# A change to a kernel

A Trainium2 kernel in Tile. Each change is traced through the code before it is run; then its result is given, and at the end why.

## The inputs

From the reference program:

~~~python
D_MODEL = 1024
BATCH = 1
SEQ = 1024
DEPTH = 1
M_HEADS = 4
M_QK = 128
M_V = 256
M_CHUNK = 128
A_HEADS = 8
A_DH = 64
A_DV = 2 * A_DH
Q_BLOCK = 128
ROPE_THETA = 10000.0
D_FF = 2816
CONV_W = 3
EPS = 1e-6
M_QK_W = M_HEADS * M_QK
M_V_W = M_HEADS * M_V
N_GATE = 4 * M_HEADS
A_QK_W = A_HEADS * 2 * A_DH
A_V_W = A_HEADS * A_DV
SPLITS = (M_QK_W, M_QK_W, M_V_W, M_V_W, N_GATE, A_QK_W, A_QK_W, A_V_W, D_MODEL, D_MODEL)
D_IN = sum(SPLITS)
kernel_name = "hybrid_mlstm_diffattn_convffn_encoder"
_first_inputs = setup_inputs
_narrow_inputs = setup_inputs
~~~

The reference program's inputs, by name, type and shape:

~~~text
x: float32 [1, 1024, 1024]
norm1: float32 [1, 1024]
w_in: float32 [1, 1024, 8208]
gate_bias: float32 [1, 16]
m_out_norm: float32 [1, 1024]
q_norm: float32 [1, 64]
k_norm: float32 [1, 64]
lam_q1: float32 [1, 64]
lam_k1: float32 [1, 64]
lam_q2: float32 [1, 64]
lam_k2: float32 [1, 64]
a_out_norm: float32 [1, 128]
p_a: float32 [1, 1024, 1024]
p_b: float32 [1, 1024, 1024]
w_o: float32 [1, 1024, 1024]
norm2: float32 [1, 1024]
w_up: float32 [1, 1024, 5632]
conv_w: float32 [1, 3, 1, 5632]
conv_b: float32 [1, 5632]
w_down: float32 [1, 2816, 1024]
~~~

## The kernel

This version passes the check below. Parts that the changes do not touch are left out, as marked.

~~~python
from contextlib import ExitStack
import numpy as np
import concourse.bass as bass
import concourse.tile as tile
from concourse import mybir
from concourse.masks import make_identity
from concourse._compat import with_exitstack
F32 = mybir.dt.float32
F32R = mybir.dt.float32r
AF = mybir.ActivationFunctionType
ALU = mybir.AluOpType
AX = mybir.AxisListType
PSUM = bass.MemoryType.PSUM
DRAM = bass.MemoryType.DRAM
P = 128
S = 1024
D = 1024
KT = D // P
NB = S // P
MH, MQK, MV = 4, 128, 256
AH, DH, DV = 8, 64, 128
DFF = 2816
NFF = DFF // P
EPS = 1e-6
LAM_INIT = 0.2
O_MQ, O_MK, O_MV, O_MO, O_MG = 0, 512, 1024, 2048, 3072
O_AQ, O_AK, O_AV, O_GA, O_GB = 3088, 4112, 5136, 6160, 7184
NEG = -1.0e30
MG = 4
NW = 4
NR = 1
HAG = ()
HAN = 4
PA = (0, 0, 0, 0, 0, 0, 1, 1)
PAW = 2
NH = 4
PRO = 4
LAST = (2, 2, 2, 2, 0, 0, 0, 0)
TURN0 = {1: (0,), 2: (2, 3)}
TURN1 = {1: (1,)}
def bc(ap, shape):
    return ap.broadcast_to(shape)
class Kern:
    def __init__(self, nc, tc, ctx, I):
        self.nc, self.tc, self.I = nc, tc, I
        self.wp = ctx.enter_context(tc.tile_pool(name="wp", bufs=1))
        self.cp = ctx.enter_context(tc.tile_pool(name="cp", bufs=1))
        self.dr = ctx.enter_context(tc.tile_pool(name="dr", bufs=1, space=DRAM))
        self.n = 0
        self.gst, self.ng, self.ny = {}, 0, 0
    def nm(self, s):
        self.n += 1
        return f"{s}_{self.n}"
    def psum(self, ctx, small, nbig=2):
        self.nbig = nbig
        self.pp = ctx.enter_context(self.tc.tile_pool(name=self.nm("pp"), bufs=1, space=PSUM, reuse_waits="tile"))
        self.sm = small
    def big(self, dt=F32):
        return self.pp.tile([P, 1024], dt, tag="big", bufs=self.nbig, name=self.nm("big"))
    def small(self, dt=F32, tag="sm"):
        return self.pp.tile([P, 512], dt, tag=tag, bufs=self.sm[tag], name=self.nm(tag))
    def split(self, hi, lo, src, lo_eng=None):
        self.nc.scalar.copy(hi, src)
        (lo_eng or self.nc.vector).tensor_tensor(lo, src, hi.bitcast(F32), op=ALU.subtract)
    def wgran(self, loads, lo_eng=None):
        nc = self.nc
        raw = self.wp.tile([P, 1024], F32, tag="wraw", bufs=NR, name=self.nm("wraw"))
        for view, src in loads:
            nc.sync.dma_start(view(raw), src)
        hi = self.wp.tile([P, 1024], F32R, tag="whi", bufs=NH, name=self.nm("whi"))
        lo = self.wp.tile([P, 1024], F32R, tag="wlo", bufs=NW, name=self.nm("wlo"))
        self.split(hi, lo, raw, lo_eng)
        return hi, lo
    def load_w(self, srcs, lo_eng=None):
        w = Weights(self, srcs, lo_eng)
        for g in range(2):
            w.load(g)
            w.make(g)
        return w
    def mm3(self, ps, a, b, start, stop, again=False):
        mm = self.nc.tensor.matmul
        mm(ps, a[0], b[0], start=start, stop=False, skip_group_check=again)
        mm(ps, a[0], b[1], start=False, stop=False, skip_group_check=again)
        mm(ps, a[1], b[0], start=False, stop=stop, skip_group_check=again)
    def proj_cm(self, ps, w, c0, x, half):
        for _ in self.proj_cm_g(ps, w, c0, x, half):
            pass
    def proj_cm_g(self, ps, w, c0, x, half):
        t = slice(half * 512, half * 512 + 512)
        for k in range(KT):
            wh, wl = w(k)
            self.mm3(ps, (wh[:, c0:c0 + P], wl[:, c0:c0 + P]),
                     (x[0][k][:, t], x[1][k][:, t]), k == 0, k == KT - 1)
            if k % 2 == 1:
                yield
    def proj_tm(self, ps, w, x, blk):
        for _ in self.proj_tm_g(ps, w, x, blk):
            pass
    def proj_tm_g(self, ps, w, x, blk):
        t = slice(blk * P, blk * P + P)
        for k in range(KT):
            self.mm3(ps, (x[0][k][:, t], x[1][k][:, t]), w(k), k == 0, k == KT - 1)
            if k % 4 == 3:
                yield
    def gate_w(self, gg):
        if gg not in self.gst and gg < 8:
            self.gst[gg] = self.load_w(self.gate_src(gg))
    def gate_src(self, gg):
        off = (O_GA, O_GB)[gg // 4] + (gg % 4) * 256
        return [self.I["w_in"][0][:, off:off + 256]]
    def gates(self, count, pool, ahead=False):
        for _ in range(count):
# ... lines 113 to 122 left out
            tg = pool.tile([P, 512], F32, tag="raw", bufs=2, name=self.nm("tg"))
            self.nc.scalar.activation(tg, ps, AF.Tanh, scale=0.5)
            self.nc.sync.dma_start(self.sig_d[gidx][m * P:(m + 1) * P, half * 512:half * 512 + 512], tg)
    def load_ha(self, rtile):
        self.ha = ([], [])
        for k in range(KT):
            self.ha[0].append(self.xs("hah", F32R))
            self.ha[1].append(self.xs("hal", F32R))
            raw = rtile(k)
            self.nc.sync.dma_start(raw, self.ha_d[k * P:(k + 1) * P, :])
            self.split(self.ha[0][k], self.ha[1][k], raw, self.nc.gpsimd if k in HAG else None)
    def early_ya(self, tg, wide):
        m = self.ny
        self.ny += 1
# ... lines 137 to 139 left out
        ps = self.big() if wide else None
        for half in range(2):
# ... lines 142 to 146 left out
class Weights:
    def __init__(self, K, srcs, lo_eng=None):
        self.K, self.srcs, self.lo_eng = K, srcs, lo_eng
        self.raw, self.gr = None, []
    def load(self, g):
        K = self.K
        self.raw = K.wp.tile([P, 1024], F32, tag="wraw", bufs=NR, name=K.nm("wraw"))
        off = 0
        for s in self.srcs:
            n = s.shape[-1]
            K.nc.sync.dma_start(self.raw.rearrange("p (k c) -> p k c", k=4)[:, :, off:off + n],
                                s[g * 512:(g + 1) * 512].rearrange("(k p) c -> p k c", p=P))
            off += n
    def make(self, g, after=None):
        K = self.K
        hi = K.wp.tile([P, 1024], F32R, tag="whi", bufs=NH, name=K.nm("whi"))
        lo = K.wp.tile([P, 1024], F32R, tag="wlo", bufs=NW, name=K.nm("wlo"))
        if after is None:
            K.split(hi, lo, self.raw, self.lo_eng)
        else:
            with K.tc.issue_after(after):
                K.split(hi, lo, self.raw, self.lo_eng)
        self.gr.append((hi.rearrange("p (k c) -> p k c", k=4), lo.rearrange("p (k c) -> p k c", k=4)))
    def __call__(self, k):
        h, l = self.gr[k // 4]
        return h[:, k % 4], l[:, k % 4]
def rstd_pow(K, out, ss, n, scr, width):
    K.nc.vector.tensor_scalar(scr, ss, 1.0 / n, EPS, op0=ALU.mult, op1=ALU.add)
    K.nc.gpsimd.tensor_tensor(out, scr, K.mhalf[:scr.shape[0], :width], op=ALU.pow)
def norm_transpose(K, xb, xT, gain, tmp, half, dst, psf):
    nc = K.nc
    xs = []
    for b4 in range(4):
        x = xb(half * 4 + b4)
        ss = tmp.tile([P, 2], F32, tag="nss", bufs=8, name=K.nm("nss"))
        junk, o = dst(x)
        nc.scalar.activation(junk, x, AF.Square, accum_out=ss[:, 0:1])
        r = tmp.tile([P, 1], F32, tag="nr", bufs=8, name=K.nm("nr"))
# ... lines 185 to 189 left out
        ps = psf(k)
        for b4 in range(4):
# ... lines 192 to 195 left out
def mlstm(K, xn, g1, gate_bias, ha_d):
    nc, tc, I = K.nc, K.tc, K.I
    w_in = I["w_in"][0]
    V, G, A, T = nc.vector, nc.gpsimd, nc.scalar, nc.tensor
    R = 36
    with tc.tile_pool(name="ml", bufs=1, reuse_waits="tile") as mp, ExitStack() as es:
        K.psum(es, {"pj": 2, "cr": 4}, 1)
        def row(tag="rA", bufs=None):
            return mp.tile([R, 1024], F32, tag="r4", bufs=9, name=K.nm("row"))
        def c8(name):
            return mp.tile([R, 8], F32, tag=name, name=name)
        mom = K.cp.tile([P, 8], F32, tag="mom", name="mom")
        nc.sync.dma_start(mom, I["m_out_norm"][0].rearrange("(k p) -> p k", p=P))
        V.tensor_scalar(mom, mom, 0.5, None, op0=ALU.mult)
        xv = I["x"][0]
        def load_x(half):
            r = []
            for b4 in range(4):
                blk = half * 4 + b4
                t = mp.tile([P, 1024], F32, tag="r4", bufs=9, name=K.nm("x"))
                nc.sync.dma_start(t, xv[blk * P:(blk + 1) * P, :])
                r.append(t)
            return r
        def norm(xs, half):
            norm_transpose(K, lambda blk: xs[blk % 4], xn, g1, mp, half,
                           lambda x: (K.big(), x), lambda k: K.small(tag="cr"))
        def project(h, first=False):
# ... lines 223 to 227 left out
            qT = mp.tile([P, 1024], F32, tag="qT", bufs=2, name=K.nm("qT"))
            kT = mp.tile([P, 1024], F32, tag="kT", bufs=1, name=K.nm("kT"))
            va = mp.tile([P, 8, MV + 1], F32, tag="va", bufs=2, name=K.nm("va"))
# ... lines 231 to 248 left out
            kt = mp.tile([P, 8, P], F32, tag="kt", bufs=2, name=K.nm("kt"))
# ... lines 250 to 257 left out
        graw = mp.tile([P, 8, 16], F32, tag="graw", name="graw")
        nc.sync.dma_start(graw, w_in[:, O_MG:O_MG + 16].rearrange("(k p) c -> p k c", p=P))
        gwh = K.wp.tile([P, 8, P], F32R, tag="whi", bufs=NH, name="gwh")
        gwl = K.wp.tile([P, 8, P], F32R, tag="wlo", bufs=NW, name="gwl")
        G.memset(gwh.bitcast(F32), 0.0)
        G.memset(gwl.bitcast(F32), 0.0)
        rb = mp.tile([R, 2], F32, tag="rb", name="rb")
# ... lines 265 to 273 left out
        for half in range(2):
# ... lines 275 to 279 left out
        def ch(r):
            return r.rearrange("p (c l) -> p c l", l=P)
        FW, BW = slice(0, 4), slice(32, 36)
# ... lines 283 to 285 left out
        for rows, pos in ((FW, 0), (BW, P - 1)):
# ... lines 287 to 290 left out
        A.activation(e, e, AF.Exp, scale=-1.0)
        A.activation(e, e, AF.Ln, bias=1.0)
        V.scalar_tensor_tensor(gf, gf, 0.0, e, op0=ALU.min, op1=ALU.subtract)
# ... lines 294 to 297 left out
        for t_ in (g, me, mn, mpv):
            G.memset(t_, 0.0)
        def scan(dst, a_, b_, rows, n, rev, op0, op1, init):
            s = slice(n - 1, None, -1) if rev else slice(0, n)
            V.tensor_tensor_scan(dst[rows, s], a_[rows, s], b_[rows, s], init, op0=op0, op1=op1)
        for rows, rev in ((FW, False), (BW, True)):
            scan(b, rst, gf, rows, 1024, rev, ALU.mult, ALU.add, 0.0)
        V.tensor_tensor(gi, gi, b, op=ALU.subtract)
        c = gi
        for rows, rev in ((FW, False), (BW, True)):
            scan(M, rneg, c, rows, 1024, rev, ALU.add, ALU.max, NEG)
        for rows, pos in ((FW, P - 1), (BW, 0)):
            V.tensor_copy(g[rows].rearrange("p (c o) -> p c o", o=1), ch(b)[rows, :, pos:pos + 1])
            V.tensor_copy(me[rows].rearrange("p (c o) -> p c o", o=1), ch(M)[rows, :, pos:pos + 1])
        V.tensor_tensor(ml, g, me, op=ALU.add)
        for rows, rev in ((FW, False), (BW, True)):
# ... lines 314 to 317 left out
        V.tensor_tensor(gm, g, mn, op=ALU.subtract)
        V.tensor_tensor(a1, gm, mpv, op=ALU.add)
        A.activation(a1, a1, AF.Exp)
        def b8(t_):
            return bc(t_.rearrange("p (c o) -> p c o", o=1), [R, 8, P])
        nu = M
        V.tensor_tensor(ch(nu), ch(M), b8(mpv), op=ALU.max)
        u_d = K.dr.tile([R, 1024], F32, tag="u_d", name="u_d")
        iw_d = K.dr.tile([R, 1024], F32, tag="iw_d", name="iw_d")
        a1_d = K.dr.tile([R, 8], F32, tag="a1_d", name="a1_d")
# ... lines 328 to 331 left out
        V.tensor_tensor(ch(iw), b8(mpv), ch(nu), op=ALU.subtract)
        A.activation(iw, iw, AF.Exp)
        G.dma_start(iw_d, iw)
        V.tensor_tensor(e2, b, nu, op=ALU.add)
        A.activation(e2, e2, AF.Exp, scale=-1.0)
        V.tensor_tensor(ch(e1), ch(c), b8(gm), op=ALU.add)
        A.activation(e1, e1, AF.Exp)
        cols = []
        for nme, r_ in (("cT", c), ("e1T", e1), ("e2T", e2)):
# ... lines 341 to 343 left out
            t_ = mp.tile([P, 8, R], F32, tag=nme, name=nme)
# ... lines 345 to 347 left out
        a1b = mp.tile([P, 2, 32], F32, tag="a1b", name="a1b")
# ... lines 349 to 351 left out
        def ogate(h):
            wo = K.load_w([w_in[:, O_MO + h * MV:O_MO + (h + 1) * MV]])
            t1 = mp.tile([P, 2, 1024], F32, tag="t1", bufs=1, name=K.nm("t1"))
            for cb in range(2):
                for half in range(2):
                    ps = K.small(tag="pj")
                    K.proj_cm(ps, wo, cb * P, xn, half)
                    A.activation(t1[:, cb, half * 512:half * 512 + 512], ps, AF.Tanh, scale=0.5)
            return t1
        def core(h, qT, kT, kt, va):
# ... lines 362 to 366 left out
            for d in range(2):
                rr = 32 * d + h
                pm = mp.tile([P, 1024], F32, tag="r4", bufs=9, name=K.nm("pm"))
# ... lines 370 to 377 left out
                qs = mp.tile([P, 1024], F32, tag="r4", bufs=9, name=K.nm("qs"))
                G.dma_start(qs, bc(iw_d[rr:rr + 1, :], [P, 1024]))
                G.tensor_tensor(qs, qT, qs, op=ALU.mult)
                kw = mp.tile([P, 8, P], F32, tag="r4", bufs=9, name=K.nm("kw"))
                V.tensor_tensor(kw, kt, bc(e1T[:, :, rr:rr + 1], [P, 8, P]), op=ALU.mult)
                dirs.append([pm, qs, kw, None])
            hs = mp.tile([P, 8, MV], F32, tag="hs", bufs=1, name=K.nm("hs"))
            junk = mp.tile([P, MV], F32, tag="mjunk", bufs=1, name=K.nm("mjunk"))
            for i in range(8):
                for d in range(2):
# ... lines 388 to 395 left out
                    if i < 7:
                        kv = K.small(tag="cr")
                        T.matmul(kv[:, :MV + 1], kw[:, j, :], va[:, j, :], start=True, stop=True)
                        Cn = mp.tile([P, MV + 1], F32, tag="C", bufs=4, name=K.nm("C"))
# ... lines 400 to 405 left out
                    dn = mp.tile([P, 2], F32, tag="dn", bufs=4, name=K.nm("dn"))
# ... lines 407 to 414 left out
                if i >= 4:
                    ss = mp.tile([P, 6], F32, tag="mss", bufs=4, name=K.nm("mss"))
# ... lines 417 to 422 left out
        def finish(h, hs, t1):
            for cb in range(2):
                for half in range(2):
                    t = slice(half * 512, half * 512 + 512)
                    ps = K.small(tag="cr")
                    for j in range(4):
                        T.transpose(ps[:, j * P:(j + 1) * P], hs[:, half * 4 + j, cb * P:(cb + 1) * P], K.ident)
                    V.tensor_scalar(t1[:, cb, t], t1[:, cb, t], 1.0, mom[:, 2 * h + cb:2 * h + cb + 1],
                                    op0=ALU.add, op1=ALU.mult)
                    V.tensor_tensor(t1[:, cb, t], t1[:, cb, t], ps, op=ALU.mult)
                nc.sync.dma_start(ha_d[(2 * h + cb) * P:(2 * h + cb + 1) * P, :], t1[:, cb, :])
# ... lines 434 to 442 left out
def attention(K, xn, hb_d):
    nc, tc, I = K.nc, K.tc, K.I
    w_in = I["w_in"][0]
    V, G, A, T = nc.vector, nc.gpsimd, nc.scalar, nc.tensor
    with tc.tile_pool(name="at", bufs=1, reuse_waits="tile") as ap, ExitStack() as es:
        K.psum(es, {"pj": 1, "po": 1, "pt": 2})
        aon = ap.tile([P, 1], F32, tag="aon", name="aon")
        nc.sync.dma_start(aon, I["a_out_norm"][0].rearrange("(p o) -> p o", o=1))
        V.tensor_scalar(aon, aon, 1.0 - LAM_INIT, None, op0=ALU.mult)
        lq = ap.tile([P, 4, DH], F32, tag="gq", name="lq")
        for j, nme in enumerate(("lam_q1", "lam_k1", "lam_q2", "lam_k2")):
            nc.sync.dma_start(lq[:, j, :], bc(I[nme], [P, DH]))
        lam = ap.tile([P, 4], F32, tag="lam", name="lam")
# ... lines 456 to 461 left out
        cos = ap.tile([P, 8, 32], F32, tag="cos", name="cos")
        sin = ap.tile([P, 8, 32], F32, tag="sin", name="sin")
        nc.sync.dma_start(cos, I["rope_cos"].rearrange("(b p) f -> p b f", p=P))
        nc.sync.dma_start(sin, I["rope_sin"].rearrange("(b p) f -> p b f", p=P))
        gq = ap.tile([P, 2, 2, DH], F32, tag="gq", name="gq")
# ... lines 467 to 473 left out
        QD, TD = 3, 2
        def later(n, f):
            pend.append([n, f])
        def tick():
            for p in list(pend):
                p[0] -= 1
                if p[0] <= 0:
                    pend.remove(p)
                    p[1]()
        def flush():
            while pend:
                tick()
        def src_v(hp):
            return [w_in[:, O_AV + hp * 256:O_AV + hp * 256 + 256]]
        def src_qk(h):
            return [w_in[:, O_AQ + h * 128:O_AQ + h * 128 + 128], w_in[:, O_AK + h * 128:O_AK + h * 128 + 128]]
        def load_v(hp, w=None):
            o = Obj()
            o.w = w or K.load_w(src_v(hp), G)
            o.v = [(ap.tile([P, 8, DV], F32R, tag="vh", bufs=3, name=K.nm("vh")),
                    ap.tile([P, 8, DV], F32R, tag="vl", bufs=3, name=K.nm("vl"))) for _ in range(2)]
            return o
        def v_piece(o, bp, tag="pj"):
            ps = K.small(tag=tag)
            for j in range(2):
                yield from K.proj_tm_g(ps[:, j * 256:(j + 1) * 256], o.w, xn, bp * 2 + j)
            raw = ap.tile([P, 512], F32, tag="raw", bufs=2, name=K.nm("raw"))
            A.copy(raw, ps)
            p3 = raw.rearrange("p (j v) -> p j v", j=2)
            for hh in range(2):
                t = slice(bp * 2, bp * 2 + 2)
                K.split(o.v[hh][0][:, t, :], o.v[hh][1][:, t, :], p3[:, :, hh * DV:(hh + 1) * DV])
        def load_qk(h, w=None):
            o = Obj()
            o.w = w or K.load_w(src_qk(h), G)
            o.q, o.k, o.st = [], [], {}
            return o
        def qk_piece(o, bp, tag="pj"):
# ... lines 512 to 514 left out
            raw = ap.tile([P, 512], F32, tag="raw", bufs=2, name=K.nm("raw"))
            A.copy(raw, ps)
            sq = ap.tile([P, 512], F32, tag="sq", bufs=1, name=K.nm("sq"))
# ... lines 518 to 521 left out
            ss = ap.tile([P, 24], F32, tag="qss", bufs=2, name=K.nm("qss"))
# ... lines 523 to 527 left out
            later(QD, lambda: qk_rope(o, bp, raw, sq, ss))
        def v4(t_):
            return t_.rearrange("p (b g f) -> p b g f", b=2, g=8)
        def v5(t_):
            return t_.rearrange("p (b g h f) -> p b g h f", b=2, g=4, h=2)
        def qk_rope(o, bp, m1, m2, ss):
# ... lines 534 to 540 left out
            st = ap.tile([P, 2, 8, DH], F32R, tag="st", bufs=2, name=K.nm("st"))
# ... lines 542 to 547 left out
        def qk_turn(o, bp):
# ... lines 549 to 551 left out
            q_ = ap.tile([P, 2, 256], F32R, tag="qst", bufs=5, name=K.nm("qst"))
            if bp % 2 == 0:
                o.k.append(ap.tile([P, 2, 2, 512], F32R, tag="kst", bufs=3, name=K.nm("kst")))
# ... lines 555 to 571 left out
        def soft(o, st, j):
            t = slice(j * P, (j + 1) * P)
            if j == 0:
                st.inv = ap.tile([P, 8], F32, tag="inv", bufs=3, name=K.nm("inv"))
            sm = ap.tile([P, 8], F32, tag="smx", bufs=3, name=K.nm("smx"))
# ... lines 577 to 583 left out
            for c_ in range(2):
                sp = sps[c_]
                V.tensor_reduce(sm[:, c_:c_ + 1], sp, op=ALU.max, axis=AX.X, negate=True)
                p_ = ap.tile([P, 1024], F32, tag=f"p{c_}", bufs=3 - 2 * c_, name=K.nm("p"))
# ... lines 588 to 594 left out
        def step(h, qp):
            st = Obj()
            st.h, st.qp, st.w = h, qp, []
            st.inv = None
            return st
        def av(st, hook):
# ... lines 601 to 604 left out
            def turn(kp):
                pt = K.small(tag="pt")
                for kk in range(2):
                    for j in range(2):
                        kb = kp * 2 + kk
                        T.transpose(pt[:, kk * 256 + j * P:kk * 256 + (j + 1) * P], st.w[j][:, kb * P:(kb + 1) * P], K.ident)
                wh = ap.tile([P, 512], F32R, tag="wTh", bufs=3, name=K.nm("wTh"))
                wl = ap.tile([P, 512], F32R, tag="wTl", bufs=3, name=K.nm("wTl"))
                K.split(wh, wl, pt)
                wT.append((wh, wl))
# ... lines 615 to 627 left out
            st.og = ap.tile([P, 256], F32, tag="og", bufs=2, name=K.nm("og"))
            A.copy(st.og, po)
            st.po = po
        def tail1(st):
            po, inv = st.po, st.inv
            for j in range(2):
                T.transpose(po[:, j * P:(j + 1) * P], st.og[:, j * P:(j + 1) * P], K.ident)
            for j in range(2):
                A.activation(st.og[:, j * P:(j + 1) * P], po[:, j * P:(j + 1) * P], AF.Square, accum_out=inv[:, 2 + j:3 + j])
            for j in range(2):
                V.scalar_tensor_tensor(inv[:, 4 + j:5 + j], inv[:, 2 + j:3 + j], inv[:, j:j + 1], inv[:, j:j + 1], op0=ALU.mult, op1=ALU.mult)
            rstd_pow(K, inv[:, 2:4], inv[:, 4:6], DV, inv[:, 6:8], 2)
        def tail2(st):
            po, inv = st.po, st.inv
            for j in range(2):
                t = slice(j * P, (j + 1) * P)
                V.tensor_scalar(st.og[:, t], po[:, t], inv[:, 2 + j:3 + j], inv[:, j:j + 1], op0=ALU.mult, op1=ALU.mult)
            for j in range(2):
                t = slice(j * P, (j + 1) * P)
                T.transpose(po[:, t], st.og[:, t], K.ident)
            oT = ap.tile([P, 256], F32, tag="oT", bufs=1, name=K.nm("oT"))
            A.activation(oT, po, AF.Copy, scale=aon)
            nc.sync.dma_start(hb_d[st.h * DV:(st.h + 1) * DV, st.qp * 256:st.qp * 256 + 256], oT)
        def run(g):
            for _ in g:
                tick()
        def both(g1, g2):
            live = [g1, g2]
            while live:
                for g in list(live):
                    if next(g, live) is live:
                        live.remove(g)
                    elif g is g2:
                        tick()
        on = vn = None
        wts = [None, None]
        def is_v(h):
            return h % 2 == 1 and h + 1 < AH
        def vtile():
            tag = ("vh", "vl")[K.ny % 2]
            t = ap.tile([P, 8, DV], F32R, tag=tag, bufs=3, name=K.nm("ya"))
            return t.bitcast(F32).rearrange("p k c -> p (k c)")
        def rtile(k):
            t = ap.tile([P, 8, DV], F32, tag=("vh", "vl")[k % 2], bufs=3, name=K.nm("hraw"))
            return t.rearrange("p k c -> p (k c)")
# ... lines 673 to 728 left out
        on = load_qk(1)
# ... lines 730 to 752 left out
        for _ in range(PAW):
            run(K.early_ya(vtile(), True))
        tail2(steps[-1])
def merge_ffn(K, ha_d, hb_d, out):
    nc, tc, I = K.nc, K.tc, K.I
    V, G, A, T = nc.vector, nc.gpsimd, nc.scalar, nc.tensor
    with tc.tile_pool(name="mf", bufs=1, reuse_waits="tile") as fp, ExitStack() as es:
        K.psum(es, {"sm": 4})
        bufs = {"wk": 2, "B": 16, "acc": 8}
        def g4(name, dt=F32, tag="A"):
            if tag == "A":
                return K.xs(name, dt)
            return fp.tile([P, 1024], dt, tag=tag, bufs=bufs[tag], name=K.nm(name))
        def h2(name, tag):
            return [g4(name + "h", F32R, tag) for _ in range(KT)], [g4(name + "l", F32R, tag) for _ in range(KT)]
        ya = [g4("ya", tag="acc") for _ in range(KT)]
# ... lines 769 to 771 left out
        def load_hb():
            k = len(hb[0])
            raw = g4("hraw", tag="wk")
            G.dma_start(raw, hb_d[k * P:(k + 1) * P, :])
            hb[0].append(g4("hbh", F32R, "B"))
            hb[1].append(g4("hbl", F32R, "B"))
            K.split(hb[0][k], hb[1][k], raw)
        y = None
        for gidx, (hx, pname) in enumerate(((K.ha, "p_a"), (hb, "p_b"))):
            if gidx == 1:
                while len(hb[0]) < KT:
                    load_hb()
                y = h2("y", "A")
            for cg in range(4):
                if gidx == 0 and K.ny >= 2 * cg + 2:
                    continue
                w = K.load_w([I[pname][0][:, cg * 256:cg * 256 + 256]])
                for cb in range(2):
# ... lines 790 to 794 left out
                    for half in range(2):
# ... lines 796 to 798 left out
                        if gidx == 0:
                            if len(hb[0]) < KT:
                                load_hb()
                            V.scalar_tensor_tensor(ya[m][:, t], tg[:, t], 1.0, ps, op0=ALU.add, op1=ALU.mult)
                        else:
                            V.scalar_tensor_tensor(tg[:, t], tg[:, t], 1.0, ps, op0=ALU.add, op1=ALU.mult)
                            V.tensor_tensor(tg[:, t], tg[:, t], ya[m][:, t], op=ALU.add)
                            K.split(y[0][m][:, t], y[1][m][:, t], tg[:, t])
        xv = I["x"][0]
        acc = []
        for blk in range(NB):
            a_ = g4("x1", tag="acc")
            nc.sync.dma_start(a_, xv[blk * P:(blk + 1) * P, :])
            acc.append(a_)
        g2 = fp.tile([P, KT], F32, tag="g2", name="g2")
        nc.sync.dma_start(g2, I["norm2"][0].rearrange("(k p) -> p k", p=P))
        pw = []
        def pair(k):
            if k % 2 == 0:
                pw.append(K.big())
            return pw[-1][:, k % 2 * 512:k % 2 * 512 + 512]
        def wo_piece(w, cg, b0):
            ps = K.small()
            for j in range(2):
                K.proj_tm(ps[:, j * 256:(j + 1) * 256], w, y, b0 + j)
            for j in range(2):
                a_ = acc[b0 + j][:, cg * 256:cg * 256 + 256]
                V.scalar_tensor_tensor(a_, ps[:, j * 256:(j + 1) * 256], 0.5, a_, op0=ALU.mult, op1=ALU.add)
        def wo(cg):
            return K.load_w([I["w_o"][0][:, cg * 256:cg * 256 + 256]])
# ... lines 829 to 833 left out
        up = Up(K, g4, acc, g2, fp)
        for i in range(2):
            for bp in range(2):
                wo_piece(ws[i], 2 + i, bp * 2)
        up.norm0([g4("nxs", tag="wk") for _ in range(2)] + [g4("nxs", tag="B") for _ in range(2)], pair)
        for i in range(2):
            for bp in range(2):
                wo_piece(ws[i], 2 + i, 4 + bp * 2)
        es.close()
        K.psum(es, {"sm": 8}, 0)
        up.run()
        down(K, g4, up, out)
class Up:
    def __init__(self, K, g4, acc, g2, fp):
        self.K, self.g4, self.acc, self.g2 = K, g4, acc, g2
        self.I = K.I
        nc = K.nc
        self.cw = fp.tile([P, 3, 44], F32, tag="cw", name="cw")
        self.cb = fp.tile([P, 44], F32, tag="cb", name="cb")
# ... lines 853 to 855 left out
        self.x1_d = K.dr.tile([S, D], F32, tag="x1_d", name="x1_d")
        self.h_d = K.dr.tile([DFF, S], F32, tag="h_d", name="h_d")
        self.A = {}
        self.fp = fp
    def block(self, name, kk, tag):
        if kk % 2 == 0:
            self.A.setdefault(name, []).append([self.g4("A" + name, F32R, tag) for _ in range(2)])
        h, l = self.A[name][kk // 2]
        t = slice(kk % 2 * 512, kk % 2 * 512 + 512)
        return h[:, t], l[:, t]
    def rows(self, half, scr):
        K, nc = self.K, self.K.nc
        out = []
        for b4 in range(4):
            blk = half * 4 + b4
            x, o = self.acc[blk], scr[b4]
            nc.gpsimd.dma_start(self.x1_d[blk * P:(blk + 1) * P, :], x)
            ss = self.fp.tile([P, 2], F32, tag="nss", bufs=8, name=K.nm("nss"))
            nc.scalar.activation(o, x, AF.Square, accum_out=ss[:, 0:1])
            r = self.fp.tile([P, 1], F32, tag="nr", bufs=8, name=K.nm("nr"))
            rstd_pow(K, r, ss[:, 0:1], D, ss[:, 1:2], 1)
            nc.vector.tensor_scalar(o, x, r, None, op0=ALU.mult)
            out.append(o)
        return out
    def turn(self, xs, k, ps):
        for b4 in range(4):
            self.K.nc.tensor.transpose(ps[:, b4 * P:(b4 + 1) * P], xs[b4][:, k * P:(k + 1) * P], self.K.ident)
    def norm0(self, scr, psf):
        nc, G, V = self.K.nc, self.K.nc.gpsimd, self.K.nc.vector
        xs = self.rows(0, scr)
        self.f = []
        for kk in range(4):
            f = self.g4("f", tag="B")
            for i, name in enumerate(("11", "12")):
                k = kk + 4 * i
                ps = psf(2 * kk + i)
                self.turn(xs, k, ps)
                h, l = self.block(name, kk, "B")
                t = slice(i * 512, i * 512 + 512)
                nc.scalar.activation(h, ps, AF.Copy, scale=self.g2[:, k:k + 1])
                V.tensor_scalar(f[:, t], ps, self.g2[:, k:k + 1], None, op0=ALU.mult)
                G.tensor_tensor(l, f[:, t], h.bitcast(F32), op=ALU.subtract)
            self.f.append(f)
    def norm1(self):
        K, nc, G, V = self.K, self.K.nc, self.K.nc.gpsimd, self.K.nc.vector
        xs = self.rows(1, [self.g4("nxs") for _ in range(4)])
        f2s = []
        def turns(kk):
            f2 = self.g4("f2", tag="wk")
            f2s.append(f2)
            for i in range(2):
                k = kk + 4 * i
                ps = K.small()
                self.turn(xs, k, ps)
                t = slice(i * 512, i * 512 + 512)
                if i == 1:
                    self.b22 = self.block("22", kk, "A" if kk < 2 else "B")
                    nc.scalar.activation(self.b22[0], ps, AF.Copy, scale=self.g2[:, k:k + 1])
                V.tensor_scalar(f2[:, t], ps, self.g2[:, k:k + 1], None, op0=ALU.mult)
                if i == 1:
                    V.tensor_tensor(self.b22[1], f2[:, t], self.b22[0].bitcast(F32), op=ALU.subtract)
        def sums(kk):
            f, f2 = self.f[kk], f2s[kk]
            a11, a12, a21, a22 = f[:, :512], f[:, 512:], f2[:, :512], f2[:, 512:]
            V.tensor_tensor(a22, a21, a22, op=ALU.add)
            V.tensor_tensor(a21, a11, a21, op=ALU.subtract)
            V.tensor_tensor(a11, a22, a11, op=ALU.subtract)
            V.tensor_tensor(a12, a12, a11, op=ALU.subtract)
            for n, (name, v) in enumerate((("S2", a11), ("S1", a22), ("S3", a21), ("S4", a12))):
                h, l = self.block(name, kk, "B" if kk >= 2 and n == 0 else "A")
                K.split(h, l, v, G if n % 2 else V)
        turns(0)
        sums(0)
        turns(1)
        sums(1)
        turns(2)
        turns(3)
        sums(2)
        sums(3)
    ORDER = (("X", "11", 0, 0), ("Y", "12", 0, 1), ("X", "S2", 1, 0), ("Z", "S1", 1, 1),
             ("X", "S3", 2, 0), ("Z", "S4", 2, 1), ("X", "22", 3, 0))
    def load(self, j):
        K = self.K
        w_up = self.I["w_up"][0]
        rs = []
        for g in range(2):
            r = self.g4("ur", tag="B").rearrange("p (k c) -> p k c", k=4)
            for i in range(2):
                c0 = i * DFF + j * P
                K.nc.sync.dma_start(r[:, :, i * P:(i + 1) * P],
                                    w_up[g * 512:(g + 1) * 512, c0:c0 + P].rearrange("(k p) c -> p k c", p=P))
            rs.append(r)
        u = {"b11": rs[0][:, :, :P], "b12": rs[0][:, :, P:], "b21": rs[1][:, :, :P], "b22": rs[1][:, :, P:], "w": []}
        return u
    def prep(self, u):
        K, V, G = self.K, self.K.nc.vector, self.K.nc.gpsimd
        def pair(*blocks):
            h = K.wp.tile([P, 1024], F32R, tag="whi", bufs=NH, name=K.nm("uh"))
            l = K.wp.tile([P, 1024], F32R, tag="wlo", bufs=NW, name=K.nm("ul"))
            for n, v in enumerate(blocks):
                t = slice(n * 512, n * 512 + 512)
                K.split(h[:, t].rearrange("p (k c) -> p k c", k=4), l[:, t].rearrange("p (k c) -> p k c", k=4), v, G)
            u["w"].append((h, l))
        pair(u["b11"], u["b21"])
        yield
        t = K.wp.tile([P, 1024], F32, tag="wraw", bufs=NR, name=K.nm("ut"))
        t3, t2 = (t[:, i * 512:i * 512 + 512].rearrange("p (k c) -> p k c", k=4) for i in range(2))
        V.tensor_tensor(t3, u["b22"], u["b12"], op=ALU.subtract)
        V.tensor_tensor(u["b12"], u["b12"], u["b11"], op=ALU.subtract)
        V.tensor_tensor(t2, u["b22"], u["b12"], op=ALU.subtract)
        pair(t2, u["b12"])
        yield
        pair(t3, u["b22"])
        yield
        V.tensor_tensor(u["b21"], u["b21"], t2, op=ALU.subtract)
        pair(u["b21"])
        yield
    def product(self, u, n, ps, start, stop):
        _, a, tile_, slot = self.ORDER[n]
        h, l = u["w"][tile_]
        for kk in range(4):
            c = slice(slot * 512 + kk * P, slot * 512 + kk * P + P)
            t = slice(kk % 2 * 512, kk % 2 * 512 + 512)
            ah, al = self.A[a][kk // 2]
            self.K.mm3(ps, (h[:, c], l[:, c]), (ah[:, t], al[:, t]), start and kk == 0, stop and kk == 3, n not in (1,))
    def first(self, u):
        K, nc, V, A = self.K, self.K.nc, self.K.nc.vector, self.K.nc.scalar
        u["X"], Y = K.small(), K.small()
        self.product(u, 0, u["X"], True, True)
        u["s"] = self.g4("s", tag="wk")
        u["ua"], u["ug"] = self.g4("u", tag="acc"), self.g4("u", tag="acc")
        A.copy(u["s"][:, :512], u["X"])
        self.product(u, 1, Y, True, True)
        V.tensor_tensor(u["ua"][:, :512], Y, u["s"][:, :512], op=ALU.add)
    def rest(self, u, nxt):
        K, nc, V, A = self.K, self.K.nc, self.K.nc.vector, self.K.nc.scalar
        X, Z = u["X"], K.small()
        step = lambda: next(nxt, None) if nxt else None
        self.product(u, 2, X, False, True)
        A.copy(u["s"][:, 512:], X)
        self.product(u, 3, Z, True, True)
        z = self.g4("z", tag="wk")
        A.copy(z[:, :512], Z)
        step()
        self.product(u, 4, X, False, True)
        V.tensor_tensor(u["ug"][:, 512:], X, z[:, :512], op=ALU.add)
        self.product(u, 5, Z, False, True)
        V.tensor_tensor(u["ug"][:, :512], Z, u["s"][:, 512:], op=ALU.add)
        step()
        self.product(u, 6, X, False, True)
        A.copy(u["ua"][:, 512:], X)
        step()
    def conv(self, u, j):
        V, A = self.K.nc.vector, self.K.nc.scalar
        c = self.g4("cv", tag="acc")
        A.activation(c, u, AF.Identity, bias=self.cb[:, j:j + 1], scale=self.cw[:, 1, j:j + 1])
        V.scalar_tensor_tensor(c[:, 1:], u[:, :1023], self.cw[:, 0, j:j + 1], c[:, 1:], op0=ALU.mult, op1=ALU.add)
        V.scalar_tensor_tensor(c[:, :1023], u[:, 1:], self.cw[:, 2, j:j + 1], c[:, :1023], op0=ALU.mult, op1=ALU.add)
        return c
    def finish(self, u, j):
        nc = self.K.nc
        g = self.conv(u["ug"], NFF + j)
        nc.scalar.activation(g, g, AF.Gelu_apprx_tanh)
        a = self.conv(u["ua"], j)
        nc.gpsimd.tensor_tensor(a, a, g, op=ALU.mult)
        nc.gpsimd.dma_start(self.h_d[j * P:(j + 1) * P, :], a)
    def run(self):
        us, ps = [self.load(0), self.load(1)], []
        ps = [self.prep(u) for u in us]
        next(ps[0])
        self.first(us[0])
        self.norm1()
        next(ps[0]), next(ps[0]), next(ps[0])
        for j in range(NFF):
            u = us[j]
            if j:
                self.first(u)
            if j + 1 < NFF:
                next(ps[j + 1])
            if j:
                self.finish(us[j - 1], j - 1)
            if j + 2 < NFF:
                us.append(self.load(j + 2))
                ps.append(self.prep(us[-1]))
            self.rest(u, ps[j + 1] if j + 1 < NFF else None)
        self.finish(us[-1], NFF - 1)
def down(K, g4, up, out):
    nc, V = K.nc, K.nc.vector
    w_dn = K.I["w_down"][0]
    for th in range(2):
        ps = [[K.small() for _ in range(2)] for _ in range(4)]
        tt = slice(th * 512, th * 512 + 512)
        for kp in range(NFF // 2):
# ... lines 1049 to 1053 left out
            for i in range(2):
# ... lines 1055 to 1057 left out
                wh = K.wp.tile([P, 1024], F32R, tag="whi", bufs=NH, name=K.nm("dh"))
                wl = K.wp.tile([P, 1024], F32R, tag="wlo", bufs=NW, name=K.nm("dl"))
# ... lines 1060 to 1065 left out
        for b4 in range(4):
# ... lines 1067 to 1078 left out
def encoder_block(ctx, tc, I, out):
    nc = tc.nc
    K = Kern(nc, tc, ctx, I)
    K.ident = K.cp.tile([P, P], F32, tag="ident", name="ident")
    make_identity(nc, K.ident)
    K.identr = K.cp.tile([P, P], F32R, tag="identr", name="identr")
    nc.scalar.copy(K.identr, K.ident)
    K.mhalf = K.cp.tile([P, 8], F32, tag="mhalf", name="mhalf")
    nc.vector.memset(K.mhalf, -0.5)
    g1 = K.cp.tile([P, KT], F32, tag="g1", name="g1")
    nc.sync.dma_start(g1, I["norm1"][0].rearrange("(k p) -> p k", p=P))
    ha_d = K.dr.tile([D, S], F32, tag="ha_d", name="ha_d")
    hb_d = K.dr.tile([D, S], F32, tag="hb_d", name="hb_d")
    sig_d = [K.dr.tile([D, S], F32, tag=f"sig{i}", name=f"sig{i}") for i in range(2)]
    ya_d = K.dr.tile([D, S], F32, tag="ya_d", name="ya_d")
    xv = I["x"][0]
    stop = I.get("_stop")
    with tc.tile_pool(name="xp", bufs=1, reuse_waits="tile") as xp:
        K.sig_d, K.ha_d, K.ya_d = sig_d, ha_d, ya_d
        K.xs = lambda name, dt=F32: xp.tile([P, 1024], dt, tag="X", bufs=16, name=K.nm(name))
        K.xn = xn = [[K.xs("xn", F32R) for k in range(KT)] for i in range(2)]
# ... lines 1100 to 1108 left out
_INS = ["x", "norm1", "w_in", "gate_bias", "m_out_norm", "q_norm", "k_norm", "lam_q1", "lam_k1", "lam_q2",
        "lam_k2", "a_out_norm", "p_a", "p_b", "w_o", "norm2", "w_up", "conv_w", "conv_b", "w_down"]
def rope_const():
    pos = np.arange(S, dtype=np.float32)
    inv = np.float32(10000.0) ** (-np.arange(0, DH, 2, dtype=np.float32) / np.float32(DH))
    ang = pos[:, None] * inv[None, :].astype(np.float32)
    cos, sin = np.cos(ang).astype(np.float32), np.sin(ang).astype(np.float32)
    return cos, sin
def kernel(**inputs):
# ... lines 1118 to 1120 left out
    arrays, I = {}, {}
    data = {n: np.ascontiguousarray(inputs[n]) for n in _INS}
    data["rope_cos"], data["rope_sin"] = rope_const()
    for name, a in data.items():
        arrays[f"in_{name}_dram"] = a
        I[name] = nc.dram_tensor(f"in_{name}_dram", a.shape, mybir.dt.from_np(a.dtype), kind="ExternalInput").ap()
    out = nc.dram_tensor("out_dram", (1, S, D), F32, kind="ExternalOutput").ap()
# ... lines 1128 to 1132 left out
~~~

## The check

Each version is built for the chip and then run in the instruction-level simulator with its race detector on. The run must end, and the outputs must be finite and agree with the reference within bounds. A version can fail by a data race, a semaphore race, a deadlock, NaN or inf, wrong values, a read of memory that it has not written, or a refusal by the build. The simulator fills memory that was never written with NaN and refuses most reads of bytes that still belong to an earlier tile. Tile gives a tile its slot at its first write; tiles of one tag take their slots in the order in which the code first writes them, while other ready work may be reordered; a deadlock over slots is found when the kernel is built.

## Change 1, to the kernel above

~~~diff
--- before.py
+++ after.py
@@ -781,7 +781,9 @@
             if gidx == 1:
                 while len(hb[0]) < KT:
                     load_hb()
-                y = h2("y", "A")
+                yt = [[[g4("y", F32R) for _ in range(KT // 2)] for _ in range(2)] for _ in range(2)]
+                y = [[[yt[p][half][k // 2][:, k % 2 * 512:k % 2 * 512 + 512] for half in range(2)]
+                      for k in range(KT)] for p in range(2)]
             for cg in range(4):
                 if gidx == 0 and K.ny >= 2 * cg + 2:
                     continue
@@ -803,7 +805,7 @@
                         else:
                             V.scalar_tensor_tensor(tg[:, t], tg[:, t], 1.0, ps, op0=ALU.add, op1=ALU.mult)
                             V.tensor_tensor(tg[:, t], tg[:, t], ya[m][:, t], op=ALU.add)
-                            K.split(y[0][m][:, t], y[1][m][:, t], tg[:, t])
+                            K.split(y[0][m][half], y[1][m][half], tg[:, t])
         xv = I["x"][0]
         acc = []
         for blk in range(NB):
@@ -820,7 +822,8 @@
         def wo_piece(w, cg, b0):
             ps = K.small()
             for j in range(2):
-                K.proj_tm(ps[:, j * 256:(j + 1) * 256], w, y, b0 + j)
+                half, b = divmod(b0 + j, 4)
+                K.proj_tm(ps[:, j * 256:(j + 1) * 256], w, [[t_[half] for t_ in p_] for p_ in y], b)
             for j in range(2):
                 a_ = acc[b0 + j][:, cg * 256:cg * 256 + 256]
                 V.scalar_tensor_tensor(a_, ps[:, j * 256:(j + 1) * 256], 0.5, a_, op0=ALU.mult, op1=ALU.add)
@@ -839,6 +842,7 @@
         for i in range(2):
             for bp in range(2):
                 wo_piece(ws[i], 2 + i, 4 + bp * 2)
+        up.ahead()
         es.close()
         K.psum(es, {"sm": 8}, 0)
         up.run()
@@ -869,12 +873,15 @@
         for b4 in range(4):
             blk = half * 4 + b4
             x, o = self.acc[blk], scr[b4]
-            nc.gpsimd.dma_start(self.x1_d[blk * P:(blk + 1) * P, :], x)
+            nc.sync.dma_start(self.x1_d[blk * P:(blk + 1) * P, :], x)
             ss = self.fp.tile([P, 2], F32, tag="nss", bufs=8, name=K.nm("nss"))
             nc.scalar.activation(o, x, AF.Square, accum_out=ss[:, 0:1])
             r = self.fp.tile([P, 1], F32, tag="nr", bufs=8, name=K.nm("nr"))
             rstd_pow(K, r, ss[:, 0:1], D, ss[:, 1:2], 1)
-            nc.vector.tensor_scalar(o, x, r, None, op0=ALU.mult)
+            if half == 1 and b4 % 2 == 0:
+                nc.scalar.activation(o, x, AF.Copy, scale=r)
+            else:
+                nc.vector.tensor_scalar(o, x, r, None, op0=ALU.mult)
             out.append(o)
         return out
     def turn(self, xs, k, ps):
@@ -885,53 +892,61 @@
         xs = self.rows(0, scr)
         self.f = []
         for kk in range(4):
-            f = self.g4("f", tag="B")
+            f = self.g4("f", tag="acc")
             for i, name in enumerate(("11", "12")):
                 k = kk + 4 * i
                 ps = psf(2 * kk + i)
                 self.turn(xs, k, ps)
-                h, l = self.block(name, kk, "B")
+                h, l = self.block(name, kk, "A")
                 t = slice(i * 512, i * 512 + 512)
-                nc.scalar.activation(h, ps, AF.Copy, scale=self.g2[:, k:k + 1])
-                V.tensor_scalar(f[:, t], ps, self.g2[:, k:k + 1], None, op0=ALU.mult)
-                G.tensor_tensor(l, f[:, t], h.bitcast(F32), op=ALU.subtract)
+                gk = self.g2[:, k:k + 1]
+                nc.scalar.activation(h, ps, AF.Copy, scale=gk)
+                V.scalar_tensor_tensor(l, ps, gk, h.bitcast(F32), op0=ALU.mult, op1=ALU.subtract)
+                nc.scalar.activation(f[:, t], ps, AF.Copy, scale=gk)
             self.f.append(f)
-    def norm1(self):
-        K, nc, G, V = self.K, self.K.nc, self.K.nc.gpsimd, self.K.nc.vector
-        xs = self.rows(1, [self.g4("nxs") for _ in range(4)])
-        f2s = []
-        def turns(kk):
-            f2 = self.g4("f2", tag="wk")
-            f2s.append(f2)
-            for i in range(2):
-                k = kk + 4 * i
-                ps = K.small()
-                self.turn(xs, k, ps)
-                t = slice(i * 512, i * 512 + 512)
-                if i == 1:
-                    self.b22 = self.block("22", kk, "A" if kk < 2 else "B")
-                    nc.scalar.activation(self.b22[0], ps, AF.Copy, scale=self.g2[:, k:k + 1])
-                V.tensor_scalar(f2[:, t], ps, self.g2[:, k:k + 1], None, op0=ALU.mult)
-                if i == 1:
-                    V.tensor_tensor(self.b22[1], f2[:, t], self.b22[0].bitcast(F32), op=ALU.subtract)
-        def sums(kk):
-            f, f2 = self.f[kk], f2s[kk]
-            a11, a12, a21, a22 = f[:, :512], f[:, 512:], f2[:, :512], f2[:, 512:]
-            V.tensor_tensor(a22, a21, a22, op=ALU.add)
-            V.tensor_tensor(a21, a11, a21, op=ALU.subtract)
-            V.tensor_tensor(a11, a22, a11, op=ALU.subtract)
-            V.tensor_tensor(a12, a12, a11, op=ALU.subtract)
-            for n, (name, v) in enumerate((("S2", a11), ("S1", a22), ("S3", a21), ("S4", a12))):
-                h, l = self.block(name, kk, "B" if kk >= 2 and n == 0 else "A")
-                K.split(h, l, v, G if n % 2 else V)
-        turns(0)
-        sums(0)
-        turns(1)
-        sums(1)
-        turns(2)
-        turns(3)
-        sums(2)
-        sums(3)
+    def norm1a(self):
+        self.xs1 = self.rows(1, [self.g4("nxs", tag="B") for _ in range(4)])
+    def norm1b(self):
+        K, nc = self.K, self.K.nc
+        self.f2, self.p22 = [], []
+        for kk in range(4):
+            if kk % 2 == 0:
+                f2 = self.g4("f2", tag="wk")
+            ps = K.small()
+            self.turn(self.xs1, kk, ps)
+            v = f2[:, kk % 2 * 512:kk % 2 * 512 + 512]
+            nc.scalar.activation(v, ps, AF.Copy, scale=self.g2[:, kk:kk + 1])
+            self.f2.append(v)
+            ps = K.small()
+            self.turn(self.xs1, kk + 4, ps)
+            self.p22.append(ps)
+    def norm1c(self):
+        K, nc, V = self.K, self.K.nc, self.K.nc.vector
+        S1 = []
+        for kk in range(4):
+            if kk % 2 == 0:
+                s1 = self.g4("S1", tag="B")
+            f, a21 = self.f[kk], self.f2[kk]
+            v = s1[:, kk % 2 * 512:kk % 2 * 512 + 512]
+            gk = self.g2[:, 4 + kk:5 + kk]
+            V.scalar_tensor_tensor(v, self.p22[kk], gk, a21, op0=ALU.mult, op1=ALU.add)
+            V.tensor_tensor(a21, f[:, :512], a21, op=ALU.subtract)
+            V.tensor_tensor(f[:, :512], v, f[:, :512], op=ALU.subtract)
+            K.split(*self.block("S2", kk, "A"), f[:, :512])
+            S1.append(v)
+        for kk in range(4):
+            K.split(*self.block("S1", kk, "A"), S1[kk])
+        for kk in range(4):
+            gk = self.g2[:, 4 + kk:5 + kk]
+            h, l = self.block("22", kk, "B")
+            nc.scalar.activation(h, self.p22[kk], AF.Copy, scale=gk)
+            V.scalar_tensor_tensor(l, self.p22[kk], gk, h.bitcast(F32), op0=ALU.mult, op1=ALU.subtract)
+        for kk in range(4):
+            K.split(*self.block("S3", kk, "B"), self.f2[kk])
+        for kk in range(4):
+            f = self.f[kk]
+            V.tensor_tensor(f[:, 512:], f[:, 512:], f[:, :512], op=ALU.subtract)
+            K.split(*self.block("S4", kk, "B"), f[:, 512:])
     ORDER = (("X", "11", 0, 0), ("Y", "12", 0, 1), ("X", "S2", 1, 0), ("Z", "S1", 1, 1),
              ("X", "S3", 2, 0), ("Z", "S4", 2, 1), ("X", "22", 3, 0))
     def load(self, j):
@@ -947,22 +962,26 @@
             rs.append(r)
         u = {"b11": rs[0][:, :, :P], "b12": rs[0][:, :, P:], "b21": rs[1][:, :, :P], "b22": rs[1][:, :, P:], "w": []}
         return u
-    def prep(self, u):
+    def prep(self, u, early=False):
         K, V, G = self.K, self.K.nc.vector, self.K.nc.gpsimd
+        lo = V if early else G
         def pair(*blocks):
             h = K.wp.tile([P, 1024], F32R, tag="whi", bufs=NH, name=K.nm("uh"))
             l = K.wp.tile([P, 1024], F32R, tag="wlo", bufs=NW, name=K.nm("ul"))
             for n, v in enumerate(blocks):
                 t = slice(n * 512, n * 512 + 512)
-                K.split(h[:, t].rearrange("p (k c) -> p k c", k=4), l[:, t].rearrange("p (k c) -> p k c", k=4), v, G)
+                K.split(h[:, t].rearrange("p (k c) -> p k c", k=4), l[:, t].rearrange("p (k c) -> p k c", k=4), v, lo)
             u["w"].append((h, l))
         pair(u["b11"], u["b21"])
-        yield
+        if not early:
+            yield
         t = K.wp.tile([P, 1024], F32, tag="wraw", bufs=NR, name=K.nm("ut"))
         t3, t2 = (t[:, i * 512:i * 512 + 512].rearrange("p (k c) -> p k c", k=4) for i in range(2))
         V.tensor_tensor(t3, u["b22"], u["b12"], op=ALU.subtract)
         V.tensor_tensor(u["b12"], u["b12"], u["b11"], op=ALU.subtract)
         V.tensor_tensor(t2, u["b22"], u["b12"], op=ALU.subtract)
+        if early:
+            yield
         pair(t2, u["b12"])
         yield
         pair(t3, u["b22"])
@@ -978,29 +997,32 @@
             t = slice(kk % 2 * 512, kk % 2 * 512 + 512)
             ah, al = self.A[a][kk // 2]
             self.K.mm3(ps, (h[:, c], l[:, c]), (ah[:, t], al[:, t]), start and kk == 0, stop and kk == 3, n not in (1,))
-    def first(self, u):
+    def first(self, u, s=None):
         K, nc, V, A = self.K, self.K.nc, self.K.nc.vector, self.K.nc.scalar
         u["X"], Y = K.small(), K.small()
         self.product(u, 0, u["X"], True, True)
-        u["s"] = self.g4("s", tag="wk")
+        if s is None:
+            u["s"] = self.g4("s", tag="wk")
+            s = u["s"][:, :512]
         u["ua"], u["ug"] = self.g4("u", tag="acc"), self.g4("u", tag="acc")
-        A.copy(u["s"][:, :512], u["X"])
+        A.copy(s, u["X"])
         self.product(u, 1, Y, True, True)
-        V.tensor_tensor(u["ua"][:, :512], Y, u["s"][:, :512], op=ALU.add)
+        V.tensor_tensor(u["ua"][:, :512], Y, s, op=ALU.add)
     def rest(self, u, nxt):
         K, nc, V, A = self.K, self.K.nc, self.K.nc.vector, self.K.nc.scalar
         X, Z = u["X"], K.small()
         step = lambda: next(nxt, None) if nxt else None
         self.product(u, 2, X, False, True)
-        A.copy(u["s"][:, 512:], X)
+        z = self.g4("z", tag="wk")
+        s2 = u["s"][:, 512:] if "s" in u else z[:, 512:]
+        A.copy(s2, X)
         self.product(u, 3, Z, True, True)
-        z = self.g4("z", tag="wk")
         A.copy(z[:, :512], Z)
         step()
         self.product(u, 4, X, False, True)
         V.tensor_tensor(u["ug"][:, 512:], X, z[:, :512], op=ALU.add)
         self.product(u, 5, Z, False, True)
-        V.tensor_tensor(u["ug"][:, :512], Z, u["s"][:, 512:], op=ALU.add)
+        V.tensor_tensor(u["ug"][:, :512], Z, s2, op=ALU.add)
         step()
         self.product(u, 6, X, False, True)
         A.copy(u["ua"][:, 512:], X)
@@ -1019,18 +1041,25 @@
         a = self.conv(u["ua"], j)
         nc.gpsimd.tensor_tensor(a, a, g, op=ALU.mult)
         nc.gpsimd.dma_start(self.h_d[j * P:(j + 1) * P, :], a)
+    def ahead(self):
+        self.us = [self.load(0), self.load(1)]
+        self.ps = [self.prep(u, True) for u in self.us[:1]] + [self.prep(self.us[1])]
+        for p in self.ps:
+            next(p)
     def run(self):
-        us, ps = [self.load(0), self.load(1)], []
-        ps = [self.prep(u) for u in us]
-        next(ps[0])
-        self.first(us[0])
-        self.norm1()
+        us, ps = self.us, self.ps
+        self.norm1a()
+        s = self.g4("s", tag="B")
+        self.first(us[0], s[:, :512])
+        self.norm1b()
+        self.first(us[1], s[:, 512:])
+        self.norm1c()
         next(ps[0]), next(ps[0]), next(ps[0])
         for j in range(NFF):
             u = us[j]
-            if j:
+            if j > 1:
                 self.first(u)
-            if j + 1 < NFF:
+            if 0 < j < NFF - 1:
                 next(ps[j + 1])
             if j:
                 self.finish(us[j - 1], j - 1)
~~~

### Trace

1. The hunks, in order.
- y: 16 tiles of tag X, regrouped so that each holds one token half and two values of k.
- split into `y[p][m][half]`.
- `wo_piece`: block index becomes `half, b`.
- `up.ahead()` added before `es.close()`.
- `rows`: the `x1_d` store moves to the sync queue; ScalarE scales two of the half-1 rows.
- `norm0`: `f` moves B to acc; blocks 11 and 12 move B to X.
- `norm1` becomes `norm1a` (nxs in B), `norm1b` (f2 in wk, four held PSUM `p22`), `norm1c` (S1 in B; blocks S2, S1 in X; 22, S3, S4 in B).
- `prep(early)`: yield moved, low half on VectorE; tags whi, wlo, wraw.
- `first`/`rest`: `s` is passed in; `s2` falls back to `z[:, 512:]`.
- `ahead`/`run`: new order.

2. y indexing. `y[p][k][half]` is 512 columns of `yt[p][half][k//2]`. In `wo_piece`, `[t_[half] for t_ in p_]` gives `x[p][k]`, sliced by `b*128` with b in 0..3. b0=6, j=1 gives half 1, b 3, columns 384:512. The index closes.

3. Tag X (16). y fills all 16. `norm0` needs 8 tiles (11 and 12, 2 pairs each). The 8 half-0 tiles have their last printed readers in `wo_piece(ws[i], 2+i, bp*2)`, before `norm0`. Lines 829-833 are left out. Blocks S2 and S1 need 8 more, from the half-1 tiles, freed by the last `wo_piece`. Total 16, which fits.

4. Does whi/wlo (4 slots) deadlock at `ahead`? `ws[0]` and `ws[1]` hold two granules each, so 4 slots. They are freed by `wo_piece` calls traced before `ahead`. Then us0 pair0 and us1 pair0 take two slots.
- `next(ps[0])` three times needs 3 tiles: two free slots plus us1 pair0, whose readers are products 0 and 1 of `first(us[1])`, already traced. us0 pair0 is also free after `first(us[0])`.
- In `rest(us0)`, the steps make us1 pairs 1, 2, 3. Step 1 follows product 3 (two slots free), step 2 follows product 5, step 3 follows product 6. Each fits.
- j=1: `next(ps[2])` makes pair0 beside us1's three, total 4. j=20: `0<20<21` gives `next(ps[21])`; j=21 makes none, and `first(us[21])` has its pair0.

5. wraw (1 slot). us0's `t` is written in `ahead` and held until the `b21` subtraction in `run`. us1 is not early, so it yields before `t`. Its `t` is first written in `rest(us0)`, after the release. No other wraw tile is written between them.

6. Early data order. `pair(b11, b21)` precedes the three subtractions as before. `b21` is modified only after its split. The generator gives 4 yields in both modes: `ahead` takes 1, `run` takes 3.

7. Tag acc (8). x1 holds 8. acc[0..3] are released after `rows(0)`, so the four `f` tiles take them. acc[4..7] are released after `norm1a`. `first(us0)` writes ua0 and `first(us1)` writes ua1; ug is first written in `rest`. The f tiles die in `norm1c`. In the loop at j=1, live are ua0, ug0, ua1, two `cv` and ug1, total 6. At j=2: ua1, ug1, ua2, two cv, ug2. No shortage.

8. Tag B (16). hb is dead after the merge. `norm0` uses 2 nxs, dead after its turns. `ahead` takes 4 ur. `norm1a` takes 4 nxs (8) and `s` makes 9. The nxs die in `norm1b` (5) and `s` dies after `first(us1)` (4). The S1 scratch takes 2 (6), freed after the S1 splits (4). Blocks 22, S3, S4 take 12, for a total of 16 exactly.
- `load(2)` at j=0 needs 2, from us0's ur, freed by the third `next(ps[0])`.
- `load(3)` at j=1 takes us1's ur, freed at the last step of `rest(us0)`.
- The count is tight and sufficient, and each release is traced before the claim.

9. Tag wk (2). The two f2 tiles fill both slots from `norm1b` to the S3 splits. Both early `first` calls use B for `s`, so nothing asks for wk there. `rest(us0)` and `rest(us1)` take one z each. From j=2, s plus z makes 2; from j=3, s of j waits for z of j-1, whose readers are in the previous `rest`.

10. PSUM sm (8 banks).
- `first(us0)`: X0 held, Y0 transient.
- `norm1b`: four `p22` held, one transient each trip, so 5 held plus 1.
- `first(us1)`: X1 held (6), Y1 transient (7).
- `norm1c` frees `p22` at block 22. `rest(us0)` takes Z beside X0 and X1.
- The peak stays within 8. Slots come from a free pool, so held tiles do not block transient ones.

11. Accumulation. Product 2 adds onto X0 with `start` False long after product 0. The Trainium skill, "PSUM — Partial Sum Buffer", states that a first matmul clears written-bits for its own bank only, and that a synchronised read mid-group is allowed. X0 keeps a full bank throughout, and the transposes go to other live tiles, so its bits survive. ScalarE and VectorE both read `ps` and `p22`; Tile serialises same-bank pairs within a tensor.

12. Values.
- `v = p22*gk + a21` is S1 = A21+A22, with `gk = g2[4+kk]` matching `turn(xs1, kk+4)`.
- `a21 = A11 - A21` is S3, written after `v` reads it.
- `f[:, :512] = S1 - A11` is S2, written after S3 reads A11.
- S4 = A12 - S2, and the split left `f[:, :512]` intact.
- These match the removed `sums`. The low halves `ps*gk - h` match the old `f - h`.
- `s2` in `z[:, 512:]` is written by `A.copy(s2, X)` before `Z + s2` reads it, and is disjoint from `z[:, :512]`.
- `s[:, :512]` and `s[:, 512:]` are each written before their add.
- All blocks exist before product 2, and products 0 and 1 need only 11 and 12.

13. Operands. Each new `scalar_tensor_tensor` has one PSUM tensor input, an SBUF input and an SBUF pointer scalar, both at partition 0. The output is an F32R SBUF tile, as in `split`. `AF.Copy` with a `[P,1]` scale is legal; `r` is F32. The sync store is F32 to F32 with no cast, so the hardware queue serves it. GpSimd reads no PSUM. No pool gains a tag or a buffer.

14. Queue order. On sync, the half-0 `x1_d` stores precede `ahead`'s loads, and the half-1 stores follow them. The only slots that the loads wait for are B slots freed earlier. `prep`'s VectorE work in `ahead` follows the `wo_piece` evacuations in trace order, so no cycle forms. The reader of `x1_d` in `down` is left out; the tile dependency is unchanged by the queue.

15. Weighing. No fault is certain. The riskiest points are tag B at exactly 16 and tag X at exactly 16. B closes because the S1 scratch is released by `K.split(*self.block("S1", kk, "A"), S1[kk])` before blocks S3 and S4 claim the last slots. A slot deadlock at the build is the remaining possibility; the forecast is a pass.

Verdict before the run: it passes the check (chance of passing: 77 in 100).

### Result

The version passed the check.

## Why change 1 passed

A near version deadlocked:

~~~text
DeadlockException: Deadlock detected!
Tile uh_2161_14561 (needed by I-14563, InstTensorCopy from kernel.py::63) is waiting for a slot of tag 'whi' of pool 'wp' (bufs=4); all of that tag's slots are held by uh_2094_14279, uh_2150_14506, uh_2152_14512, uh_2154_14519.
Tile f2_2119_14375 (needed by I-14381, InstActivation from kernel.py::918) is waiting for a slot of tag 'wk' of pool 'mf' (bufs=2); all of that tag's slots are held by f2_2114_14352, s_2109_14321.
[cut]
~~~

From that version to this one:

~~~diff
--- before.py
+++ after.py
@@ -1050,5 +1050,5 @@
         us, ps = self.us, self.ps
         self.norm1a()
-        s = self.g4("s", tag="wk")
+        s = self.g4("s", tag="B")
         self.first(us[0], s[:, :512])
         self.norm1b()
~~~

The tightest place is the scratch `s` in `run`. It is written by `first(us[0], s[:, :512])` and read last by `first(us[1], s[:, 512:])`, so it lives across `norm1b`. There `f2 = self.g4("f2", tag="wk")` takes two tiles, both held until the S3 splits in `norm1c`, and `bufs` gives `"wk": 2`. The line `s = self.g4("s", tag="B")` keeps `s` out of that tag; B then holds 4 ur, 4 nxs and `s`, 9 of 16.

The rule comes from the code and the message: a tile holds its slot from first write to last use, so live tiles of a tag must fit its bufs.

The near version has `tag="wk"` there. Its message shows `f2_2119_14375` waiting for wk, held by `f2_2114_14352` and `s_2109_14321`. Likely `first(us[1])`, which frees `s`, sits behind the stalled `norm1b` work; the message is cut and does not name that pair. The whi wait of `uh_2161_14561` likely follows. By the order of the names, three of the holders are us0's pairs 1 to 3, which free only through `rest(us[0])`, whose products start with blocks made from `f2`. The fourth, `uh_2094_14279`, is us1's pair 0, which frees through `first(us[1])`; its products need only blocks 11 and 12.

Before the change `s` also stood in wk across `norm1`, but `sums(0)` read its `f2` out before `turns(1)` claimed another. Only `turns(3)` stood before the `sums` of the trip ahead of it, and `sums(2)` reads nothing that `turns(3)` writes, so it could run first. A chip run: not run.

The trace in hindsight. The forecast was right. Step 9 decided it: two f2 tiles fill wk, and "Both early `first` calls use B for `s`". Step 8 recounts to 16 (4 ur, 12 block tiles), step 10 to a peak of 7. Step 13 is false in one detail: the `scalar_tensor_tensor` that makes S1 writes `v`, a slice of `self.g4("S1", tag="B")`, which is F32 by default and not F32R; nothing turned on it. Step 15 ranked B and X as riskiest, while the near version broke on wk. Steps 3, 4 and 14 rested on left-out lines: the earlier readers of y, the making of `ws`, the reader of `x1_d`. The free pool in step 10 went untested against the code. The result settles the doubt over a slot deadlock at the build.

To carry over. When a change moves work so that a scratch tile stays live across another phase, count the live tiles of its tag against bufs at each first write inside that phase. Include tiles whose last read comes only in a later phase.
